# A change to a kernel

A Trainium2 kernel in raw Bass. Each change is traced through the code before it is run; then its result is given, and at the end why.

## The inputs

From the reference program:

~~~python
D_MODEL = 1024
BATCH = 1
SEQ = 256
DEPTH = 2
HEAD_DIM = 64
N_HEADS = D_MODEL // HEAD_DIM
SB_HEADS = N_HEADS // 4
DIL_HEADS = N_HEADS - SB_HEADS
DIL_PATTERNS = ((128, 1), (512, 4), (2048, 16))
DIL_GROUP_HEADS = DIL_HEADS // len(DIL_PATTERNS)
OUT_WIDTH = (SB_HEADS + DIL_GROUP_HEADS) * HEAD_DIM
BLOCK = 128
N_BUCKETS = 32
MAX_DISTANCE = 2048
D_FF = 2816
RWKV_HEAD = 64
RWKV_HEADS = D_MODEL // RWKV_HEAD
D_DECAY_LORA = 64
D_AAA_LORA = 64
D_GATE_LORA = 160
NORM_EPS = 1e-6
GN_EPS = 64e-5
NEG_INF = -1e30
N_EVEN = (DEPTH + 1) // 2
N_ODD = DEPTH // 2
GRID_W = 64
CTX_LEN = 256
Q_BLOCK = 128
ROPE_THETA = 10000.0
EPS = 1e-6
N_MOD = 6
N_BRANCH = 3
CONV_DIM = 512
CONV_WIDTH = 31
MLA_HEADS = 8
MLA_Q_RANK = 384
MLA_KV_RANK = 256
MLA_NOPE = 64
MLA_ROPE = 32
MLA_V = 64
MLA_QK = MLA_NOPE + MLA_ROPE
GQA_HEADS = 8
GQA_KV_HEADS = 2
GQA_HEAD_DIM = 64
GQA_GROUP = GQA_HEADS // GQA_KV_HEADS
FFN_CONV_WIDTH = 3
MLA_SCALE = MLA_QK ** -0.5
def setup_inputs(seed=0):
    out = dict(first_inputs(seed))
    for name, value in second_inputs(seed + 1).items():
        if name != "x":
            out[name + "_2"] = value
    return out
def setup_inputs(seed=0):
    import zlib
    import numpy as np
    out = dict(_drawn_inputs(seed))
    spreads = {}
    factors = {'attn_q_norm': 7.578,
     'attn_k_norm': 7.41,
     'rw_w1': 8.0,
     'rw_w2': 8.0,
     'rw_a1': 3.104,
     'rw_a2': 3.08,
     'rw_kk': 5.546,
     'rw_lnx_g': 2.925,
     'rw_lnx_b': 8.0,
     'ctx_2': 4.494,
     'b_mod_2': 5.698,
     'g_norm1_2': 8.0,
     'g_norm2_2': 3.517,
     'b_gate_2': 8.0,
     'conv_dw_b_2': 8.0,
     'conv_ln_g_2': 8.0,
     'conv_ln_b_2': 8.0,
     'g_q_a_2': 8.0,
     'w_q_b_2': 3.815,
     'g_kv_a_2': 8.0,
     'g_mla_q_2': 8.0,
     'g_mla_k_2': 8.0,
     'g_gqa_q_2': 8.0,
     'g_gqa_k_2': 8.0,
     'ffn_dw_b_2': 8.0}
    for name, (base, spread) in spreads.items():
        noise = np.random.default_rng([zlib.crc32(name.encode()), seed]).standard_normal(out[name].shape)
        drawn = base * np.exp(spread * noise) if base else spread * noise
        out[name] = __import__('jax').numpy.asarray(drawn.astype(out[name].dtype))
    for name, factor in factors.items():
        out[name] = (out[name] * factor).astype(out[name].dtype)
    return out
~~~

## The kernel

This version passes the check below. Parts that the changes do not touch are left out, as marked.

~~~python
from contextlib import ExitStack
import concourse.bass as bass
import concourse.mybir as mybir
import numpy as np
F32 = mybir.dt.float32
F32R = mybir.dt.float32r
BF16 = mybir.dt.bfloat16
ALU = mybir.AluOpType
ACT = mybir.ActivationFunctionType
AX_X = mybir.AxisListType.X
P = 128
D = 1024
# ... lines 13 to 17 left out
FPAIRS = FF // 256
# ... lines 19 to 21 left out
SB_HEADS, DIL_HEADS, GROUP = 4, 12, 4
# ... lines 23 to 25 left out
CONV, TAPS = 512, 31
QR, KVR = 384, 256
MH, NOPE, ROPE, QK = 8, 64, 32, 96
GH, GKV = 8, 2
DEPTH = 2
ROPE_COLS = 2 * P + 4 * S
FTILES = 3 * FPAIRS
MOD_GROUP = 3
MOD_GROUPS = DEPTH * 48 // MOD_GROUP
MOD_FFNS = 4
MOD_ROUNDS = MOD_GROUPS // MOD_FFNS
QUARTERS = 4
RING = 3
BLOCKS = 16
TILE = BLOCKS * P
# ... lines 41 to 46 left out
VCOL = {}
# ... lines 48 to 53 left out
CCOL = {}
# ... lines 55 to 60 left out
def dilated_valid(head, dist):
    group = head // GROUP
# ... lines 63 to 125 left out
SPLIT_AT = 18920
STREAM_H_AT = 29416
ARENA = STREAM_H_AT + KT * S
HALF = TILE // 2
class Link:
    def __init__(self, eng, sem):
        self.eng, self.sem, self.n, self.loop = eng, sem, 0, 0
    def mark(self, ins):
        ins.then_inc(self.sem, 1)
        self.n += 1
    def wait(self):
        self.eng.wait_ge(self.sem, self.loop + self.n)
# ... lines 138 to 142 left out
        self.pe, self.ring, self.loaded, self.freed, self.n = pe, ring, loaded, freed, 0
        self.pending = False
    def take(self, blocks=1):
# ... lines 146 to 157 left out
def build(nc, d, out, ffn_tiles, stream_tiles):
    tiles = d["weights"].shape[0]
    ctx = ExitStack()
    with ctx:
        def sb(name, cols, dt=F32, parts=P):
            return ctx.enter_context(nc.sbuf_tensor(name, [parts, cols], dt))
        def sem(name):
            return ctx.enter_context(nc.semaphore(name))
        ring = ctx.enter_context(nc.sbuf_tensor("ring", [P, RING, TILE], F32))
# ... lines 167 to 169 left out
        half_parts = ctx.enter_context(nc.sbuf_tensor("half_parts", [P, 3, 2, HALF], F32R))
# ... lines 171 to 182 left out
        w_parts = parts("w_parts", SPLIT_AT, 2, 2, TILE)
# ... lines 184 to 251 left out
        mod_w = [carve(4096, MOD_GROUP, D), carve(11752, MOD_GROUP, D)]
        cond_row = [carve(7168, D), carve(17896, D)]
# ... lines 254 to 258 left out
        mod = [vec[:, VCOL["mod"] + 96 * l:VCOL["mod"] + 96 * l + 96].rearrange("p (m c) -> p m c", c=2) for l in range(DEPTH)]
# ... lines 260 to 262 left out
        rope = carve(10472, ROPE_COLS)
# ... lines 264 to 282 left out
        std_m = carve(6264, MH, S)
        prob = carve(5240, 2, 2, 512)
        pT = [carve(7288, 2 * NT, S), glu_gate]
        STREAMS = [dict(i=0, x=cx, cond=1, layer=0, slot=0, rope=False, full=True, ready="c_ready", need=0),
# ... lines 287 to 290 left out
        FULL = {0: 0, 1: 1, 3: 2}
# ... lines 292 to 304 left out
        loaded = [sem(f"tile_loaded{i}") for i in range(RING)]
        mod_in = [sem(f"mod_loaded{i}") for i in range(2)]
        NAMES = """freed const_loaded x_loaded zero_set pe_step act_step dve_step pool_step
            sq_ready ss_ready std_ready h_ready x_ready gate_ready up_ready gate_used act_ready down_done bank_done h_scaled
            mm_ready mm_evac proj_ready bias_in bias_mm bias_row bias_out bias_ready flip_ready flip_used
            v_ready v_evac qk_sq qk_ss qk_std qk_normed sb_z sb_abs sb_log sb_sp sb_cum sb_arg sb_w sb_o merged_ready
# ... lines 311 to 317 stand in the diff
        block = ctx.enter_context(nc.Block())
        @block.sync
        def _(sp):
# ... lines 321 to 323 left out
            for t in range(RING):
                sp.dma_start(ring[:, t, :], d["weights"][t]).then_inc(loaded[t], 16)
            rounds = tiles // RING
            with sp.Fori(1, rounds) as r:
                for t in range(RING):
                    sp.wait_ge(s["freed"], (r - 1) * RING + t + 1)
                    sp.dma_start(ring[:, t, :], d["weights"][bass.ds(r * RING + t, 1)].rearrange("a p n -> (a p) n"))\
                      .then_inc(loaded[t], 16)
            for t in range(rounds * RING, tiles):
                sp.wait_ge(s["freed"], t - RING + 1)
                sp.dma_start(ring[:, t % RING, :], d["weights"][t]).then_inc(loaded[t % RING], 16)
            sp.wait_ge(s["x_ready"], 10 * QUARTERS)
            sp.dma_start(out.rearrange("p (k t) -> p k t", k=KT), x[:]).then_inc(s["out_done"], 16)
            sp.wait_ge(s["out_done"], 16)
        @block.gpsimd
# ... lines 339 to 381 stand in the diff
            pool.dma_start(one_hot, d["one_hot"]).then_inc(s["bias_in"], 16)
            pool.dma_start(dmask, d["dmask"]).then_inc(s["bias_in"], 16)
            pool.dma_start(sbc, d["sbc"]).then_inc(s["bias_in"], 16)
# ... lines 385 to 387 left out
            pool.dma_start(flipped, bass.AP(scratch, 0, [[1, P], [384, DIL_HEADS], [1, S]])).then_inc(s["bias_ready"], 16)
# ... lines 389 to 394 left out
            for c in range(NT):
                for l in range(6):
                    for b in range(NB):
# ... lines 398 to 401 left out
                        at = CCOL["levels_t"] + l * P
# ... lines 403 to 410 left out
            ffn(3)
            def gated_channels(t):
                edge = TAPS // 2
                pool.wait_ge(s["mm_evac"], t["mm"] + 11)
                link.mark(nc.gpsimd.memset(glu[:, :, 0:edge], 0.0))
# ... lines 416 to 436 stand in the diff
            mm_n = [0]
            def norm(n):
                for k in range(KT):
                    if k % 2 == 0:
                        pe.wait_ge(s["sq_ready"], QUARTERS * n + k // 2 + 1)
# ... lines 442 to 461 left out
            def ffn(n, h_need):
                base, t0, u0 = n * FPAIRS, ffn_tiles[n], n * FTILES
                assert w.n == t0 * BLOCKS
                pe.wait_ge(s["std_ready"], h_need)
# ... lines 466 to 482 stand in the diff
                            if m == k == 0:
# ... lines 484 to 491 stand in the diff
                            if m == 0 and k % 2 == 0:
                                pe.wait_ge(s["h_high"], QUARTERS * n + k // 2 + 1)
# ... lines 494 to 500 stand in the diff
                            if m == 0 and k % 2 == 0:
                                pe.wait_ge(s["h_low"], QUARTERS * n + k // 2 + 1)
# ... lines 503 to 511 stand in the diff
                                                act_parts[:, buf, 0, cols], act_parts[:, buf, 1, cols], False, last and r == 1)
                            if r == m == 0:
                                first.then_inc(s["freed"], 1)
                            if last and r == 1 and m % 2 == 1 and m < KT - 1:
# ... lines 516 to 531 left out
            def attention(h_need):
                pe.wait_ge(s["h_ready"], QUARTERS * h_need)
# ... lines 534 to 594 left out
                def turn(j):
                    pe.wait_ge(s["dl_p"], j + 1)
                    for g in range(3):
                        for c in range(3):
                            cols = slice(c * P, (c + 1) * P)
# ... lines 600 to 766 left out
            halves = [0]
            def split_block():
                opens = w.n % (BLOCKS // 2) == 0
# ... lines 770 to 775 left out
                high, low = [half_parts[:, (halves[0] - 1) % 3, part, b:b + P] for part in range(2)]
# ... lines 777 to 785 left out
            def split_one(blocks):
                pe.wait_ge(s["mm_evac"], mm_n[0] - 3)
                for m in blocks:
                    for k in range(KT):
                        high, low, opens = split_block()
# ... lines 791 to 797 left out
            def split_opening(i):
                for m in range(2):
# ... lines 800 to 802 left out
                    blocks = [split_block() for _ in range(KT)]
# ... lines 804 to 818 left out
            def stream(t):
                i, full, slot = t["i"], t["full"], t["slot"]
                flat = lambda v: v.rearrange("p a b -> p (a b)")
# ... lines 822 to 993 left out
        def _(actv):
# ... lines 995 to 997 left out
            def norm(n, src, need):
                count = need[1]
                for p in range(QUARTERS):
                    if need[0] in (s["x_ready"], s["c_ready"]):
                        actv.wait_ge(need[0], QUARTERS * (count - 1) + p + 1)
# ... lines 1003 to 1006 left out
                a(std[:, 0, 0:S], ps[:, 4, 0:S], ACT.Sqrt, bias=NORM_EPS, scale=1.0 / D).then_inc(s["std_ready"], 1)
            def shifted_high(n, l, cond, at, high, ready):
                for q in range(QUARTERS):
                    actv.wait_ge(s["h_scaled"], QUARTERS * (n - 6) + q + 1)
                    for k in (2 * q, 2 * q + 1):
                        ins = a(high[:, k, :], h[:, k, :], ACT.Identity, bias=mod[l][:, at + k, cond:cond + 1])
                    ins.then_inc(s[ready], 1)
            def splitter(n):
                t0 = ffn_tiles[n]
                def high(t, i=0):
                    at, to = (t0 + t) % RING, (t0 + t) % 2
# ... lines 1018 to 1024 stand in the diff
                    high(0)
                def begin(h_need):
                    for q in range(QUARTERS):
                        actv.wait_ge(s["h_ready"], QUARTERS * (h_need - 1) + q + 1)
                        a(h_parts[:, 0, 2 * q:2 * q + 2, :], h[:, 2 * q:2 * q + 2, :], ACT.Copy).then_inc(s["h_high"], 1)
                    high(1)
                return high, high_first, begin
            def ffn(n, h_need):
                base = n * FPAIRS
                high, _, begin = splitter(n)
                def step(j, buf, i, t, tiles=3, first=False):
                    actv.wait_ge(s["gate_ready"], base + j + 1)
                    if not first:
                        actv.wait_ge(s["act_ready"], base + j - 1)
                    a(silu_g[:, buf, :], ps[:, 2 * buf, :], ACT.Silu).then_inc(s["gate_used"], 1)
                    for k in range(tiles):
                        high(t + k, i)
                begin(h_need)
                step(0, 0, 0, 2, tiles=2, first=True)
                actv.wait_ge(s["cond_in"], 32 * (n + 1))
                a(cond_row[0], cond_row[0], ACT.Silu)
                a(cond_row[1], cond_row[1], ACT.Silu).then_inc(s["cond_ready"], 1)
                step(1, 1, 0, 4, first=True)
                with actv.Fori(1, (FPAIRS - 1) // 2) as i:
                    for half in range(2):
                        step(2 * i + half, half, i, 1 + 3 * half)
                step(FPAIRS - 1, 0, 0, FTILES - 2, tiles=2)
# ... lines 1052 to 1166 left out
            def conv_ffn(n, t):
                base, at = n * FPAIRS, (n - 4) * FPAIRS
                high, _, _ = splitter(n)
                def step(j, buf, i, t, first=False):
                    def side_out(side, need, done):
                        actv.wait_ge(s[need], base + j + 1)
                        a(gp[buf][:, 2 * side:2 * side + 2, 1:S + 1], ps[:, 2 * buf + side, :].rearrange("p (m t) -> p m t", m=2),
                          ACT.Copy).then_inc(s[done], 1)
# ... lines 1175 to 1182 stand in the diff
                    a(silu_g[:, buf, :], tc[buf][:, 0:2, :].rearrange("p m t -> p (m t)"), ACT.Silu).then_inc(s["silu_ready"], 1)
# ... lines 1184 to 1191 stand in the diff
                high(6)
                with actv.Fori(1, (FPAIRS - 1) // 2) as i:
                    for half in range(2):
                        step(2 * i + half, half, i, 1 + 3 * half)
                        high(2 + 3 * half, i)
                        high(3 + 3 * half, i)
                step(FPAIRS - 1, 0, 0, FTILES - 2)
                high(FTILES - 1)
            halves = [0]
            def high_halves(t, upto):
                while halves[0] < t["half"] + upto:
                    u = halves[0]
                    tile, half = divmod(t["halves"][u - t["half"]], 2)
                    tile += stream_tiles[t["i"]]
                    actv.wait_ge(loaded[tile % RING], 16 * (tile // RING + 1))
                    if u >= 3:
                        actv.wait_ge(s["half_used"], u - 1)
                    a(half_parts[:, u % 3, 0, :], ring[:, tile % RING, half * HALF:(half + 1) * HALF], ACT.Copy).then_inc(s["half_high"], 1)
                    halves[0] += 1
# ... lines 1211 to 1214 left out
            def stream(t):
# ... lines 1216 to 1244 left out
                evac(k_g[:, slot:slot + S], cols=slice(0, S), fold=0, square=sq_g[:, 4, :], squared="in_sq")
                ahead(t)
                actv.wait_ge(s["mm_ready"], mm_n[0] + 1)
                a(v_g[:, slot // P:slot // P + NT, :], ps[:, mm_n[0] % 4, :].rearrange("p (m t) -> p m t", m=2)[:, :, 0:P], ACT.Copy)\
                    .then_inc(s["mm_evac"], 1)
                mm_n[0] += 1
# ... lines 1251 to 1256 stand in the diff
                if full:
                    root(stds[:, 1, :], ps[:, 4, S:2 * S], QR)
                    root(stds[:, 2:6, :].rearrange("p m t -> p (m t)"), ps[:, 5:7, :].rearrange("p b t -> p (b t)"), HD)
                root(stds[:, 6, :], ps[:, 7, 0:S], HD).then_inc(s["in_std"], 1)
                if full:
                    evac(glu[:, 0:2, TAPS // 2:TAPS // 2 + S])
# ... lines 1263 to 1272 left out
                def merge_gates(first, count):
                    for m in range(2 * first, 2 * (first + count)):
                        evac(gates[:, m, :], ACT.Sigmoid, bias=V("b_gate", 24 * l + m), cols=slice((m % 2) * S, (m % 2 + 1) * S), fold=0,
                             last=m % 2 == 1)
                std_flat, sums = std_m[0:QK].rearrange("p m t -> p (m t)"), ps[0:QK, 4:8, :].rearrange("p b t -> p (b t)")
                if full:
# ... lines 1279 to 1281 left out
                    actv.wait_ge(s["in_normed"], 2 * i + 2)
                    root(std_flat, sums, QK).then_inc(s["mq_std"], 1)
                actv.wait_ge(s["mm_evac"], mm_n[0] if not full else mm_n[0] - 2)
                a(sq[0:QK], k_m[0:QK, :, slot:slot + S], ACT.Square).then_inc(s["mk_sq"], 1)
# ... lines 1286 to 1288 left out
                else:
                    actv.wait_ge(s["in_normed"], 2 * i + 2)
                actv.wait_ge(s["mk_ss"], i + 1)
                root(std_flat, sums, QK).then_inc(s["mk_std"], 1)
                if full:
                    merge_gates(4, 8)
                    actv.wait_ge(s["glu_gated"], n + 1)
# ... lines 1296 to 1315 left out
                actv.wait_ge(s["glu_ss"], n + 1)
                root(std[:, 0, 0:S], ps[:, 5, 0:S], CONV).then_inc(s["glu_std"], 1)
                actv.wait_ge(s["glu_norm"], n + 1)
                for k in range(4):
                    ins = a(conv[:, k, :], conv[:, k, :], ACT.Silu, bias=V("conv_ln_b", 4 * l + k))
                ins.then_inc(s["glu_out"], 1)
# ... lines 1322 to 1336 left out
            high_first(2, s["freed"], ffn_tiles[2] - 1)
            norm(3, x[:], (s["x_ready"], 3))
            ffn(2, 4)
            norm(4, x[:], (s["x_ready"], 4))
            rwkv()
            high_first(3, s["y_ready"], 4)
            norm(5, x[:], (s["x_ready"], 5))
            ffn(3, 6)
# ... lines 1345 to 1352 stand in the diff
        def _(dve):
            link = Link(dve, s["dve_step"])
            tt, ts, stt = nc.vector.tensor_tensor, nc.vector.tensor_scalar, nc.vector.scalar_tensor_tensor
            def norm(n, src, gain):
                dve.wait_ge(s["std_ready"], n + 1)
                link(nc.vector.reciprocal(rstd[:, 0, 0:S], std[:, 0, 0:S]))
# ... lines 1359 to 1362 left out
            def splitter(n):
                t0, u0 = ffn_tiles[n], n * FTILES
                def minus(out, whole, high):
# ... lines 1366 to 1373 stand in the diff
                        dve.wait_ge(s["h_high"], QUARTERS * n + q + 1)
                        minus(h_parts[:, 1, ks, :], h[:, ks, :], h_parts[:, 0, ks, :]).then_inc(s["h_low"], 1)
                    low(1)
                def activation(j, buf, gate, up, first):
                    whole = act[:, buf].rearrange("p r t -> p (r t)")
# ... lines 1379 to 1382 left out
                    minus(act_parts[:, buf, 1, :], whole, act_parts[:, buf, 0, :]).then_inc(s["act_ready"], 1)
# ... lines 1384 to 1386 left out
            def shifted_low(l, cond, at, high, low, need, count, ready):
                for q in range(QUARTERS):
                    dve.wait_ge(s[need], QUARTERS * count + q + 1)
# ... lines 1390 to 1393 left out
            def ffn(n, then=None):
                base = n * FPAIRS
                low, begin, activation = splitter(n)
                def modulate_tile(i, half, q):
                    if q == 0:
                        dve.wait_ge(mod_in[half], 16 * (n * MOD_ROUNDS // 2 + i))
                        if half == 1:
                            dve.wait_ge(s["mod_used"], n * MOD_ROUNDS + 2 * i - 1)
                    for c, into in enumerate((mod_prod[:, q, :], mod_w[half][:, q, :])):
                        at = MOD_GROUP * half + q
                        ins = nc.vector.tensor_tensor_reduce(into, mod_w[half][:, q, :], cond_row[c], 1.0, 0.0, ALU.mult, ALU.add,
                                                             mod_part[:, at, c:c + 1])
# ... lines 1406 to 1424 stand in the diff
                dve.wait_ge(s["cond_ready"], n + 1)
                rounds, before = (FPAIRS - 1) // 2 - 1, link.n
                with dve.Fori(1, rounds + 1) as i:
# ... lines 1428 to 1430 left out
                    dve.wait_ge(s["mod_used"], n * MOD_ROUNDS + 2 * i)
                    at = VCOL["mod"] + 4 * MOD_GROUP * (n * MOD_ROUNDS // 2 + i - 1)
                    sums = vec[:, bass.ds(at, 4 * MOD_GROUP)]
                    tt(sums, sums, mod_part.rearrange("p m c -> p (m c)"), ALU.add).then_inc(s["mod_done"], 1)
                    dve.wait_ge(s["mod_done"], n * MOD_ROUNDS // 2 + i)
# ... lines 1436 to 1440 left out
                for b in range(4):
# ... lines 1442 to 1446 left out
                    stt(out=xb, in0=ps[:, 4 + b, :], scalar=0.5, in1=xb, op0=ALU.mult, op1=ALU.add).then_inc(s["x_ready"], 1)
            def add_projection(n):
                for p in range(4):
                    dve.wait_ge(s["proj_ready"], 4 * n + p + 1)
                    xb = x[:, 2 * p:2 * p + 2, :].rearrange("p m t -> p (m t)")
                    tt(xb, xb, ps[:, p, :], ALU.add).then_inc(s["x_ready"], 1)
# ... lines 1453 to 1456 left out
            def attention(mm0):
                keep = sbc[:, 0:SBW]
                neg = sbc[:, SBW:2 * SBW]
                flat = lambda v: v.rearrange("p a b -> p (a b)")
# ... lines 1461 to 1508 left out
            def rwkv(mm0):
                flat = lambda v: v.rearrange("p a b -> p (a b)")
# ... lines 1511 to 1630 left out
            def conv_ffn(n, t):
                base, at, l = n * FPAIRS, (n - 4) * FPAIRS, t["layer"]
                xb, cond = t["x"], t["cond"]
# ... lines 1634 to 1636 left out
                low, _, activation = splitter(n)
                def step(j, buf, i, t, first=False):
                    def taps(side):
                        for tap, q in [(tap, 2 * side + m) for tap in range(3) for m in range(2)]:
                            f = (22 if q < 2 else 0) + 2 * j + q % 2
                            src = gp[buf][:, q, tap:tap + S]
                            if tap == 0:
                                link.mark(ts(tc[buf][:, q, :], src, col(f + w_at), col(f + b_at), ALU.mult, ALU.add))
                                continue
                            dve.wait_ge(link.sem, link.loop + link.n - 1 + (q % 2 if tap == 2 else 0))
                            ins = stt(out=tc[buf][:, q, :], in0=src, scalar=col(f + w_at + 44 * tap), in1=tc[buf][:, q, :],
                                      op0=ALU.mult, op1=ALU.add)
                            if tap == 1:
                                link.mark(ins)
                            else:
# ... lines 1652 to 1662 stand in the diff
                    if t + 2 < FTILES:
                        low(t + 2, i)
                shifted_low(l, cond, 24, h_parts[:, 0], h_parts[:, 1], "h_high", n, "h_low")
                low(1)
                step(0, 0, 0, 1, first=True)
                step(1, 1, 0, 4, first=True)
                rounds, before = (FPAIRS - 1) // 2 - 1, link.n
                with dve.Fori(1, rounds + 1) as i:
                    link.loop = (i - 1) * 20
                    for half in range(2):
                        step(2 * i + half, half, i, 1 + 3 * half)
# ... lines 1674 to 1679 stand in the diff
                    elif m % 2 == 0:
                        dve.wait_ge(s["bank_done"], 3 * n + m // 2 + 1)
                    ins = stt(out=xb[:, m, :], in0=ps[:, 4 + m // 2, (m % 2) * S:(m % 2 + 1) * S], scalar=mod[l][:, 40 + m, cond:cond + 1],
# ... lines 1683 to 1701 stand in the diff
                    ins = scale(kva[:, k, :], V("g_kv_a", 2 * l + k), stds[:, 0, :])
                ins.then_inc(s["in_normed"], 1)
                gqa = stds[:, 2 if full else 6:7, :]
                link(nc.vector.reciprocal(flat(gqa), flat(gqa)))
                if full:
# ... lines 1707 to 1714 stand in the diff
                                link.mark(ts(conv[:, b, :], src, wt, V("conv_b", 4 * l + b), ALU.mult, ALU.add))
                                continue
                            dve.wait_ge(link.sem, link.n - len(blocks) + 1 + (blocks.index(b) if tap == TAPS - 1 else 0))
                            ins = stt(out=conv[:, b, :], in0=src, scalar=wt, in1=conv[:, b, :], op0=ALU.mult, op1=ALU.add)
                            if tap == TAPS - 1:
                                ins.then_inc(s["glu_in"], 1)
                            else:
                                link.mark(ins)
# ... lines 1723 to 1737 stand in the diff
                if t["rope"]:
                    over = lambda v, parts, n: v[0:parts].unsqueeze(1).broadcast_to((parts, n, S))
# ... lines 1740 to 1765 stand in the diff
                    if j >= 2:
                        dve.wait_ge(s["at_e"], base + j - 1)
                    link(nc.vector.tensor_reduce(nmax[:, j % 2, :], ps[:, 2 * (j % 2):2 * (j % 2) + 2, 0:keys], AX_X, ALU.max))
                    ts(nmax[:, j % 2, :], nmax[:, j % 2, :], -(QK ** -0.5 if j < MH else HD ** -0.5), None, ALU.mult).then_inc(s["at_max"], 1)
                row_max(0)
                for j in range(HEADS):
# ... lines 1772 to 1778 left out
                    if j in (MH, HEADS - 1):
                        dve.wait_ge(s["at_o"], base + (MH if j == MH else HEADS))
                        nc.vector.tensor_copy(flat(o_m if j == MH else o_g), ps[:, 6:8, :].rearrange("p b t -> p (b t)")).then_inc(s["at_out"], 1)
                dve.wait_ge(s["glu_sum"], n + 1)
                for b in range(4):
                    link.mark(stt(out=conv[:, b, :], in0=ps[:, 4, 0:S], scalar=-1.0 / CONV, in1=conv[:, b, :], op0=ALU.mult, op1=ALU.add))
                link.wait()
                tt(flat(sq[:, 0:4, :]), flat(conv), flat(conv), ALU.mult).then_inc(s["glu_sq"], 1)
                for at_b, b in enumerate((1, 2, 0)):
                    for p in range(4):
                        at = mm + 33 + 4 * at_b + p
                        dve.wait_ge(s["mm_ready"], at + 1)
                        g, o = flat(gates[:, 8 * b + 2 * p:8 * b + 2 * p + 2, :]), flat(branches[:, 2 * p:2 * p + 2, :])
                        if at_b == 0:
                            tt(o, ps[:, at % 4, :], g, ALU.mult).then_inc(s["mm_evac"], 1)
                            continue
                        tt(g, ps[:, at % 4, :], g, ALU.mult).then_inc(s["mm_evac"], 1)
                        dve.wait_ge(s["mm_evac"], at + 1)
                        if at_b == 2:
                            link.wait()
                        link.mark(tt(o, o, g, ALU.add))
                    if at_b == 0:
                        dve.wait_ge(s["glu_std"], n + 1)
# ... lines 1802 to 1804 left out
                        ins.then_inc(s["glu_norm"], 1)
                link.wait()
# ... lines 1807 to 1824 left out
            ffn(1, then=lambda: first_low(2))
            norm(3, x, lambda k: V("ffn_norm", 2 * KT + k))
            ffn(2)
# ... lines 1828 to 1834 stand in the diff
                    open_stream(t)
                stream(t, t["mm"])
# ... lines 1837 to 1851 left out
def stream_blocks(a, l, full):
    cuts, at = {}, 0
# ... lines 1854 to 1873 left out
def pack_weights(a):
    out, ffn_tiles, stream_tiles = [], [], []
    def at_ffn():
        ffn_tiles.append(sum(len(b) for b in out) // BLOCKS)
    def ffn(l, i):
        at_ffn()
        return ffn_blocks(a["ffn_w_gate"][l, i], a["ffn_w_up"][l, i], a["ffn_w_down"][l, i])
# ... lines 1881 to 1892 left out
    for l, full in ((0, True), (0, True), (1, False), (1, True)):
        stream_tiles.append(sum(len(b) for b in out) // BLOCKS)
# ... lines 1895 to 1922 left out
def kernel(**inputs):
# ... lines 1924 to 1928 left out
    weights, ffn_tiles, stream_tiles = pack_weights(a)
# ... lines 1930 to 1940 left out
~~~

## The check

Each version is built for the chip and then run in the instruction-level simulator with its race detector on. The run must end, and the outputs must be finite and agree with the reference within bounds. A version can fail by a data race, a semaphore race, a deadlock, NaN or inf, wrong values, a read of memory that it has not written, or a refusal by the build. The simulator fills memory that was never written with NaN and refuses most reads of bytes that still belong to an earlier tile.

## Change 1, to the kernel above

~~~diff
--- before.py
+++ after.py
@@ -311,7 +311,7 @@
             dl_s dl_max dl_e dl_p dl_t dl_pt dl_o out_done
             mix_ready rw_pow rw_decay rw_sq rw_ss rw_sqrt rw_rk rw_bs rw_scaled rw_turn rw_turned rwA rwA_evac am_ready inv_B inv_Bs inv_C inv_T
             rw_kr_scaled rw_v_turned gn_mean gn_normed gn_affine y_ready rw_x rw_xs rw_u rw_us rw_y rw_s rw_ys rw_s0 gn_sum gn_sq gn_ss gn_std
-            ctx_in c_ready cond_in cond_ready mod_used mod_done w_high w_low_front w_low_back h_high h_low half_high half_low half_used stream_h_high stream_h_low up_used conv_done silu_ready in_sq in_ss in_std in_normed glu_gated glu_in glu_sum glu_sq glu_ss glu_std glu_norm glu_out
+            ctx_in c_ready cond_in cond_ready mod_used mod_done w_high w_low h_high h_low half_high half_low half_used stream_h_high stream_h_low up_used conv_done silu_ready in_sq in_ss in_std in_normed glu_gated glu_in glu_sum glu_sq glu_ss glu_std glu_norm glu_out
             mq_sq mq_ss mq_std mq_normed mk_sq mk_ss mk_std mk_normed rot_m_done rot_used roped at_s at_max at_e at_p at_t at_pt at_o at_out""".split()
         sems = {n: sem(n) for n in NAMES}
         s = sems
@@ -339,43 +339,18 @@
         def _(pool):
             nc.gpsimd.memset(zero_row[:], 0.0).then_inc(s["zero_set"], 1)
             def ffn(n):
-                t0, u0 = ffn_tiles[n], n * FTILES
-                def low(t, i=0):
-                    at = (t0 + t) % RING
-                    pool.wait_ge(s["w_high"], 2 * (u0 + t) + 1 + 12 * i)
-                    nc.gpsimd.tensor_tensor(w_parts[:, (t0 + t) % 2, 1, TILE // 2:], ring[:, at, TILE // 2:], w_parts[:, (t0 + t) % 2, 0, TILE // 2:],
-                                            ALU.subtract).then_inc(s["w_low_back"], 1)
-                def load_group(g):
-                    b = g % 2 if isinstance(g, int) else None
-                    pool.dma_start(mod_w[b].rearrange("p n k -> p (n k)"), d["mod_weights"][n * MOD_ROUNDS + g]).then_inc(mod_in[b], 16)
-                def round_of_tiles(i, last=False):
-                    for half in range(2):
-                        for t in range(3):
-                            low(8 + 3 * half + t, i)
-                        if n < MOD_FFNS and not last:
-                            pool.wait_ge(s["mod_used"], n * MOD_ROUNDS + 2 * i + half + 1)
-                            group = n * MOD_ROUNDS + 2 * i + half + 2
-                            pool.dma_start(mod_w[half].rearrange("p n k -> p (n k)"),
-                                           d["mod_weights"][bass.ds(group, 1)].rearrange("a p n -> (a p) n")).then_inc(mod_in[half], 16)
-                low(0)
                 if n == MOD_FFNS - 1:
                     pool.wait_ge(s["x_ready"], 5 * QUARTERS)
                     pool.dma_start(cx.rearrange("p k t -> p (k t)"), d["ctx"]).then_inc(s["ctx_in"], 16)
                     pool.dma_start(rope, d["rope"]).then_inc(s["ctx_in"], 16)
-                if n < MOD_FFNS:
-                    if n:
-                        pool.wait_ge(s["x_ready"], (0, 2, 3, 5)[n] * QUARTERS)
-                    for c in range(2):
-                        pool.dma_start(cond_row[c], d["cond"][:, c * D:(c + 1) * D].broadcast_to((P, D))).then_inc(s["cond_in"], 16)
-                    for g in range(2):
-                        load_group(g)
-                for t in range(1, 8):
-                    low(t)
-                rounds = (FTILES - 9) // 6
-                with pool.Fori(0, rounds - 1) as i:
-                    round_of_tiles(i)
-                round_of_tiles(rounds - 1, last=True)
-                low(FTILES - 1)
+                if n:
+                    pool.wait_ge(s["x_ready"], (0, 2, 3, 5)[n] * QUARTERS)
+                for c in range(2):
+                    pool.dma_start(cond_row[c], d["cond"][:, c * D:(c + 1) * D].broadcast_to((P, D))).then_inc(s["cond_in"], 16)
+                for g in range(MOD_ROUNDS):
+                    if g >= 2:
+                        pool.wait_ge(s["mod_used"], n * MOD_ROUNDS + g - 1)
+                    pool.dma_start(mod_w[g % 2].rearrange("p n k -> p (n k)"), d["mod_weights"][n * MOD_ROUNDS + g]).then_inc(mod_in[g % 2], 16)
             ffn(0)
             pool.wait_ge(s["x_ready"], QUARTERS)
             pool.dma_start(rel, d["rel_bias"]).then_inc(s["bias_in"], 16)
@@ -416,21 +391,9 @@
                 link.mark(nc.gpsimd.memset(glu[:, :, edge + S:S + 2 * edge], 0.0))
                 link.wait()
                 nc.gpsimd.tensor_tensor(glu[:, :, edge:edge + S], glu[:, :, edge:edge + S], glu_gate, ALU.mult).then_inc(s["glu_gated"], 1)
-            def low_halves(t, which):
-                for v in which:
-                    tile, half = divmod(t["halves"][v], 2)
-                    u = t["half"] + v
-                    pool.wait_ge(s["half_high"], u + 1)
-                    nc.gpsimd.tensor_tensor(half_parts[:, u % 3, 1, :], ring[:, (stream_tiles[t["i"]] + tile) % RING, half * HALF:(half + 1) * HALF],
-                                            half_parts[:, u % 3, 0, :], ALU.subtract).then_inc(s["half_low"], 1)
             for t in STREAMS:
                 if t["full"]:
-                    low_halves(t, range(20))
                     gated_channels(t)
-                    low_halves(t, range(20, 44))
-                    ffn(4 + FULL[t["i"]])
-                else:
-                    low_halves(t, range(5))
         @block.tensor
         def _(pe):
             w = Weights(pe, ring, loaded, s["freed"])
@@ -466,17 +429,16 @@
                 pe.wait_ge(s["zero_set"], 1)
                 for bank in range(4, 8):
                     pe.matmul(ps[:, bank, :], zero_row[:, 0:P], zero_row[:], start=True, stop=False, skip_group_check=True)
-                def arrived(t, i):
-                    pe.wait_ge(s["w_low_front"], u0 + t + 1 + 6 * i)
-                    pe.wait_ge(s["w_low_back"], u0 + t + 1 + 6 * i)
+                def arrived(t, i, half):
+                    pe.wait_ge(s["w_low"], 2 * (u0 + t) + half + 1 + 12 * i)
                 def product(t, b, into, high, low, start, stop):
                     wh, wl = [w_parts[:, (t0 + t) % 2, part, b * P:(b + 1) * P] for part in range(2)]
                     first = pe.matmul(into, wh, high, start=start, stop=False, skip_group_check=True)
                     pe.matmul(into, wh, low, start=False, stop=False, skip_group_check=True)
                     return first, pe.matmul(into, wl, high, start=False, stop=stop, skip_group_check=True)
                 def project(t, i, bank):
-                    arrived(t, i)
                     for m in range(2):
+                        arrived(t, i, m)
                         for k in range(KT):
                             first, mm = product(t, m * KT + k, ps[:, bank, m * S:(m + 1) * S], h_parts[:, 0, k, :], h_parts[:, 1, k, :],
                                                 k == 0, k == KT - 1)
@@ -484,8 +446,8 @@
                                 first.then_inc(s["freed"], 1)
                     return mm
                 def first_gate():
-                    pe.wait_ge(s["w_high"], 2 * u0 + 2)
                     for m in range(2):
+                        pe.wait_ge(s["w_high"], 2 * u0 + m + 1)
                         into = ps[:, 0, m * S:(m + 1) * S]
                         part = lambda which, k: w_parts[:, t0 % 2, which, (m * KT + k) * P:(m * KT + k + 1) * P]
                         for k in range(KT):
@@ -494,7 +456,7 @@
                             mm = pe.matmul(into, part(0, k), h_parts[:, 0, k, :], start=(k == 0), stop=False, skip_group_check=True)
                             if m == k == 0 and t0:
                                 mm.then_inc(s["freed"], 1)
-                        arrived(0, 0)
+                        arrived(0, 0, m)
                         for k in range(KT):
                             pe.matmul(into, part(1, k), h_parts[:, 0, k, :], start=False, stop=False, skip_group_check=True)
                         for k in range(KT):
@@ -503,9 +465,9 @@
                             mm = pe.matmul(into, part(0, k), h_parts[:, 1, k, :], start=False, stop=(k == KT - 1), skip_group_check=True)
                     return mm
                 def down(t, i, buf, j, last=False):
-                    arrived(t, i)
                     pe.wait_ge(s["act_ready"], base + j + 1)
                     for r in range(2):
+                        arrived(t, i, r)
                         cols = slice(r * S, (r + 1) * S)
                         for m in range(KT):
                             first, mm = product(t, r * KT + m, ps[:, 4 + m // 2, (m % 2) * S:(m % 2 + 1) * S],
@@ -1018,7 +980,7 @@
                     actv.wait_ge(loaded[at], 16 * ((t0 + t) // RING + 1) + 16 * (6 // RING) * i)
                     if t >= 2:
                         actv.wait_ge(s["freed"], t0 + t - 1 + 6 * i)
-                    for cols in (slice(TILE // 2, TILE), slice(0, TILE // 2)):
+                    for cols in (slice(0, TILE // 2), slice(TILE // 2, TILE)):
                         a(w_parts[:, to, 0, cols], ring[:, at, cols], ACT.Copy).then_inc(s["w_high"], 1)
                 def high_first(sem, count):
                     actv.wait_ge(sem, count)
@@ -1175,8 +1137,7 @@
                     if not first:
                         actv.wait_ge(s["conv_done"], 4 * (at + j - 1))
                     side_out(0, "gate_ready", "gate_used")
-                    if t is not None:
-                        high(t, i)
+                    high(t, i)
                     actv.wait_ge(s["conv_done"], 4 * (at + j) + 2)
                     if not first:
                         actv.wait_ge(s["act_ready"], base + j - 1)
@@ -1184,8 +1145,7 @@
                     side_out(1, "up_ready", "up_used")
                 shifted_high(NORMS[t["i"]] + 1, t["layer"], t["cond"], 24, h_parts[:, 0], "h_high")
                 high(1)
-                step(0, 0, 0, None, first=True)
-                high(2)
+                step(0, 0, 0, 2, first=True)
                 high(3)
                 step(1, 1, 0, 4, first=True)
                 high(5)
@@ -1251,6 +1211,8 @@
                 if full:
                     evac(glu_gate[:, 0:2, :], ACT.Sigmoid)
                     evac(glu_gate[:, 2:4, :], ACT.Sigmoid)
+                if full:
+                    high_halves(t, 19)
                 actv.wait_ge(s["in_ss"], i + 1)
                 root = lambda dst, src, n: a(dst, src, ACT.Sqrt, bias=NORM_EPS, scale=1.0 / n)
                 root(stds[:, 0, :], ps[:, 4, 0:S], KVR)
@@ -1345,8 +1307,8 @@
             for t in STREAMS:
                 if t["i"] in (0, 1, 2):
                     actv.wait_ge(*((s["x_ready"], 6 * QUARTERS), (s["c_ready"], 2 * QUARTERS), (s["x_ready"], 8 * QUARTERS))[t["i"]])
+                high_halves(t, 2)
                 norm(NORMS[t["i"]], t["x"], (s[t["ready"]], t["need"]) if t["need"] else (s["ctx_in"], 32))
-                high_halves(t, 2)
                 shifted_high(NORMS[t["i"]], t["layer"], t["cond"], 0, stream_high, "stream_h_high")
                 stream(t)
         @block.vector
@@ -1366,8 +1328,10 @@
                     return stt(out=out, in0=whole, scalar=1.0, in1=high, op0=ALU.mult, op1=ALU.subtract)
                 def low(t, i=0):
                     at, to = (t0 + t) % RING, (t0 + t) % 2
-                    dve.wait_ge(s["w_high"], 2 * (u0 + t) + 2 + 12 * i)
-                    minus(w_parts[:, to, 1, 0:TILE // 2], ring[:, at, 0:TILE // 2], w_parts[:, to, 0, 0:TILE // 2]).then_inc(s["w_low_front"], 1)
+                    for half in range(2):
+                        cols = slice(half * TILE // 2, (half + 1) * TILE // 2)
+                        dve.wait_ge(s["w_high"], 2 * (u0 + t) + half + 1 + 12 * i)
+                        minus(w_parts[:, to, 1, cols], ring[:, at, cols], w_parts[:, to, 0, cols]).then_inc(s["w_low"], 1)
                 def begin():
                     for q in range(QUARTERS):
                         ks = slice(2 * q, 2 * q + 2)
@@ -1406,19 +1370,21 @@
                     if q == MOD_GROUP - 1:
                         ins.then_inc(s["mod_used"], 1)
                 def step(j, buf, i, t, first=False, mod=False):
+                    opens = first and t == 1
                     if mod:
                         modulate_tile(i, buf, 0)
-                    if not first or t > 1:
-                        low(t, i)
+                    low(2 if opens else t, i)
                     dve.wait_ge(s["gate_used"], base + j + 1)
                     dve.wait_ge(s["up_ready"], base + j + 1)
                     activation(j, buf, silu_g[:, buf, :], ps[:, 2 * buf + 1, :], first)
-                    low(t + 1, i)
+                    if not opens:
+                        low(t + 1, i)
                     if mod:
                         modulate_tile(i, buf, 1)
-                        modulate_tile(i, buf, 2)
                     if t + 2 < FTILES:
                         low(t + 2, i)
+                    if mod:
+                        modulate_tile(i, buf, 2)
                 begin()
                 step(0, 0, 0, 1, first=True)
                 step(1, 1, 0, 4, first=True)
@@ -1652,11 +1618,12 @@
                                 ins.then_inc(s["conv_done"], 1)
                     dve.wait_ge(s["gate_used"], base + j + 1)
                     taps(0)
-                    if not first or t > 1:
-                        low(t, i)
+                    opens = first and t == 1
+                    low(2 if opens else t, i)
                     dve.wait_ge(s["up_used"], at + j + 1)
                     taps(1)
-                    low(t + 1, i)
+                    if not opens:
+                        low(t + 1, i)
                     dve.wait_ge(s["silu_ready"], at + j + 1)
                     dve.wait_ge(s["conv_done"], 4 * (at + j) + 4)
                     activation(j, buf, silu_g[:, buf, :], tc[buf][:, 2:4, :].rearrange("p r t -> p (r t)"), first)
@@ -1674,6 +1641,8 @@
                 link.loop = 0
                 link.n = before + 20 * rounds
                 step(FPAIRS - 1, 0, 0, FTILES - 2)
+                if t["i"] < 3:
+                    lows(STREAMS[t["i"] + 1], 2)
                 for m in range(KT):
                     if m == KT - 2:
                         dve.wait_ge(s["down_done"], base + FPAIRS)
@@ -1683,19 +1652,29 @@
                               in1=xb[:, m, :], op0=ALU.mult, op1=ALU.add)
                     if m % 2 == 1:
                         ins.then_inc(s[t["ready"]], 1)
+            halves = [0]
+            def lows(t, upto):
+                while halves[0] < t["half"] + upto:
+                    u = halves[0]
+                    tile, half = divmod(t["halves"][u - t["half"]], 2)
+                    dve.wait_ge(s["half_high"], u + 1)
+                    stt(out=half_parts[:, u % 3, 1, :], in0=ring[:, (stream_tiles[t["i"]] + tile) % RING, half * HALF:(half + 1) * HALF], scalar=1.0,
+                        in1=half_parts[:, u % 3, 0, :], op0=ALU.mult, op1=ALU.subtract).then_inc(s["half_low"], 1)
+                    halves[0] += 1
             def open_stream(t):
                 mod_norm(NORMS[t["i"]], t["x"], "g_norm1", t["layer"], t["cond"], 0)
                 shifted_low(t["layer"], t["cond"], 0, stream_high, stream_low, "stream_h_high", t["i"], "stream_h_low")
             def stream(t, mm):
                 i, full, slot, l = t["i"], t["full"], t["slot"], t["layer"]
                 flat = lambda v: v.rearrange("p a b -> p (a b)")
-                last = 7 if full else 4
                 key = k_g[:, slot:slot + S]
+                lows(t, 19 if full else 5)
                 dve.wait_ge(s["in_std"], i + 1)
                 scale = lambda v, g, r: stt(out=v, in0=v, scalar=g, in1=r, op0=ALU.mult, op1=ALU.mult)
                 low_rank = stds[:, 0:2 if full else 1, :]
                 link(nc.vector.reciprocal(flat(low_rank), flat(low_rank)))
                 if full:
+                    lows(t, 20)
                     for k in range(3):
                         scale(qa[:, k, :], V("g_q_a", 3 * l + k), stds[:, 1, :])
                 for k in range(2):
@@ -1707,8 +1686,8 @@
                     scale(flat(q_g), V("g_gqa_q", l), flat(stds[:, 2:6, :]))
                 scale(key, V("g_gqa_k", l), stds[:, 6, :]).then_inc(s["in_normed"], 1)
                 qf, kf = flat(q_m[0:QK]), k_m[0:QK, :, slot:slot + S]
-                def depthwise_conv(blocks):
-                    for tap in range(TAPS):
+                def depthwise_conv(blocks, taps=range(TAPS)):
+                    for tap in taps:
                         for b in blocks:
                             wt, src = V("conv_w", (TAPS * l + tap) * 4 + b), glu[:, b, tap:tap + S]
                             if tap == 0:
@@ -1723,15 +1702,26 @@
                 if full:
                     n = FULL[i]
                     dve.wait_ge(s["glu_gated"], n + 1)
-                    depthwise_conv((0, 1, 2))
+                    for part, upto in ((range(10), 22), (range(10, 18), 23), (range(18, 25), 24), (range(25, TAPS), 25)):
+                        depthwise_conv((0, 1, 2), part)
+                        lows(t, upto)
                     dve.wait_ge(s["mq_std"], n + 1)
                     dve.wait_ge(s["mm_evac"], mm + 15)
-                    link(nc.vector.reciprocal(flat(std_m[0:QK]), flat(std_m[0:QK])))
+                    for c in range(4):
+                        link.mark(nc.vector.reciprocal(flat(std_m[0:QK, 2 * c:2 * c + 2]), flat(std_m[0:QK, 2 * c:2 * c + 2])))
+                        if c < 3:
+                            lows(t, 26 + c)
+                    link.wait()
                     scale(qf, V("g_mla_q", l)[0:QK], flat(std_m[0:QK])).then_inc(s["mq_normed"], 1)
                 dve.wait_ge(s["mk_std"], i + 1)
                 if not full:
+                    lows(STREAMS[i + 1], 2)
                     open_stream(STREAMS[i + 1])
-                link(nc.vector.reciprocal(flat(std_m[0:QK]), flat(std_m[0:QK])))
+                for c in range(4):
+                    link.mark(nc.vector.reciprocal(flat(std_m[0:QK, 2 * c:2 * c + 2]), flat(std_m[0:QK, 2 * c:2 * c + 2])))
+                    if full:
+                        lows(t, 29 + c)
+                link.wait()
                 scale(kf, V("g_mla_k", l)[0:QK], std_m[0:QK]).then_inc(s["mk_normed"], 1)
                 if not full:
                     return
@@ -1740,26 +1730,40 @@
                     fold = lambda v: v.rearrange("p b (m t) -> p (b m) t", m=2)
                     dve.wait_ge(s["rot_m_done"], 3 * l + 1)
                     tt(sq[0:QK], fold(ps[0:QK, 4:8, :]), over(sin_m, QK, MH), ALU.mult).then_inc(s["rot_used"], 1)
+                    lows(t, 33)
                     link(tt(q_m[0:QK], q_m[0:QK], over(cos_m, QK, MH), ALU.mult))
+                    lows(t, 34)
                     dve.wait_ge(s["rot_used"], 2 * l + 1)
                     link(tt(qf, qf, flat(sq[0:QK]), ALU.add))
-                    depthwise_conv((3,))
+                    lows(t, 35)
+                    depthwise_conv((3,), range(7))
+                    lows(t, 36)
+                    depthwise_conv((3,), range(7, TAPS))
                     dve.wait_ge(s["rot_m_done"], 3 * l + 2)
                     tt(sq[0:QK], fold(ps[0:QK, 4:8, :]), over(sin_m, QK, MH), ALU.mult).then_inc(s["rot_used"], 1)
+                    lows(t, 37)
                     dve.wait_ge(s["mk_normed"], i + 1)
                     link(tt(kf, kf, over(cos_m, QK, MH), ALU.mult))
+                    lows(t, 38)
                     dve.wait_ge(s["rot_used"], 2 * l + 2)
                     tt(kf, kf, sq[0:QK], ALU.add)
+                    lows(t, 40)
                     dve.wait_ge(s["rot_m_done"], 3 * l + 3)
                     link.mark(tt(sq_g[:, 0:4, :], fold(ps[:, 4:6, :]), over(sin_g, P, 4), ALU.mult))
+                    lows(t, 41)
                     link.mark(tt(sq_g[:, 4, :], ps[:, 6, 0:S], sin_g, ALU.mult))
                     link.mark(tt(q_g, q_g, over(cos_g, P, 4), ALU.mult))
+                    lows(t, 42)
                     link(tt(key, key, cos_g, ALU.mult))
                     tt(flat(q_g), flat(q_g), flat(sq_g[:, 0:4, :]), ALU.add)
                     tt(key, key, sq_g[:, 4, :], ALU.add)
+                    lows(t, 44)
+                else:
+                    for c in range(8):
+                        depthwise_conv((3,), range(4 * c, min(4 * c + 4, TAPS)))
+                        lows(t, 33 + c)
+                    lows(t, 44)
                 nc.vector.memset(rden, 0.0).then_inc(s["roped"], 1)
-                if not t["rope"]:
-                    depthwise_conv((3,))
                 keys, base = slot + S, HEADS * n
                 def row_max(j):
                     dve.wait_ge(s["at_s"], base + j + 1)
@@ -1828,7 +1832,7 @@
             norm(4, x, lambda k: V("mix_norm", KT + k))
             rwkv(8)
             norm(5, x, lambda k: V("ffn_norm", 3 * KT + k))
-            ffn(3)
+            ffn(3, then=lambda: lows(STREAMS[0], 2))
             dve.wait_ge(s["ctx_in"], 32)
             for t in STREAMS:
                 if t["i"] < 3:
~~~

### Trace

1. Hunks in order.
- NAMES: `w_low_front` and `w_low_back` are merged into `w_low`.
- GpSimd `ffn`: its `low` subtractions go. Only the `cond_row`, `mod_w`, `cx` and `rope` loads remain, with `mod_used` waits.
- GpSimd `low_halves` and its `ffn(4 + ...)` call are removed.
- PE: `arrived` takes a half, and `first_gate` waits `w_high` per half.
- ACT `high`: the two column halves are issued front first.
- ACT `conv_ffn`: `high(2)` moves inside step 0.
- ACT stream: a `high_halves(t, 19)` is added before `in_ss`, and `high_halves(t, 2)` moves ahead of `norm`.
- DVE `low`: it now covers both halves of a tile and increments `w_low` twice.
- DVE `step` of both FFNs: low(2) is taken in step 0.
- DVE `conv_ffn` tail, `stream` and `ffn(3)`: `lows` calls on `half_parts[.., 1, ..]` wait `half_high` and increment `half_low`.

2. Weight tiles: does DVE produce each low exactly once and in order? FPAIRS is 11, so FTILES is 33.
- `begin` ends with low(1). Step 0 (t=1, `opens`) does 2, then skips t+1, then 3. Step 1 does 4, 5, 6.
- Loop trip i=1 does 7..9 and 10..12, and trip i=4 does 25..30. The last step (t=31) does 31 and 32, and `t + 2 < FTILES` stops 33.
- Each tile adds two to `w_low`, and `arrived` waits `2*(u0+t)+half+1+12*i`, which is six tiles per trip.
- The production of low(0) is on left-out lines, but the sequence from 1 on is gapless.

3. Which half does a `w_high` count name? ACT now issues front, then back. DVE waits `2*(u0+t)+half+1` and `first_gate` waits `2*u0+m+1`. Blocks `m*KT+k` with m=0 are the front half. These agree.

4. Can low(2) in step 0 block DVE before its activation? ACT does Silu, increments `gate_used`, then runs high(2), which waits `freed >= t0+1`, meaning tile 1 has been opened. Tile 1 needs only low(1), which `begin` has already issued. In `conv_ffn`, high(2) follows `side_out(0)`, and DVE needs it after `taps(0)`. It does not depend on the second taps. No cycle arises here.

5. GpSimd loads: group g fills buffer g%2 after `mod_used >= n*MOD_ROUNDS + g - 1`, so group g-2 has been used. For g=2 that is one past the stage base. `MOD_ROUNDS` is 32/4 = 8, and groups 0..7 are loaded once each. This is consistent with the DVE waits `16*(n*MOD_ROUNDS//2 + i)`.

6. `half_parts` slots: may DVE overwrite a low slot that PE still reads? `lows` waits `half_high >= u+1`. ACT raised that only after `half_used >= u-1`, which guards the slot for both parts. Operands are plain SBUF F32/F32R tensors for `scalar_tensor_tensor`, the same form as `minus`. No race is visible.

7. Inside a full stream: ACT reaches `high_halves(t, 19)` after the glu_gate evacuations. Half 18 needs 17 openings, that is halves 0..16, whose lows DVE has issued by the end of `lows(t, 19)`, before it waits `in_std`. The PE ordering between is partly left out. Nothing printed makes these two wait on one another.

8. Cross-stage calls: what must ACT have passed before the first two halves of a stream exist? ACT's loop is:
`actv.wait_ge(*((s["x_ready"], 6 * QUARTERS), (s["c_ready"], 2 * QUARTERS), (s["x_ready"], 8 * QUARTERS))[t["i"]])`
and only then `high_halves(t, 2)`. So stream 0's `half_high` requires `x_ready >= 24`, stream 1's requires `c_ready >= 8`, and stream 2's requires `x_ready >= 32`. The move put `high_halves` ahead of `norm`, but it remains behind this wait.

9. When does DVE reach those counts? Take stream 0 finishing. The DVE `conv_ffn` tail now reads: last `step`, then `if t["i"] < 3: lows(STREAMS[t["i"] + 1], 2)`, then the `for m in range(KT)` loop whose odd m do `ins.then_inc(s[t["ready"]], 1)`.
- For stream 0, `ready` is `c_ready`. The loop adds four, at m = 1, 3, 5, 7.
- The target of 8 is two rounds of four. The first can only be the branch merge of stream 0 (its lines are left out), and the second is this loop.
- The parallel x chain confirms the unit. SP's final wait is `10 * QUARTERS`: six from the four FFNs, attention and rwkv, then two each for streams 1 and 3.

10. Follow it. DVE stands in `lows(STREAMS[1], 2)` at `dve.wait_ge(s["half_high"], u + 1)` with u = STREAMS[1]["half"]. The only printed increment of `half_high` is in ACT's `high_halves`, for that u in stream 1's iteration. `ahead(t)` of stream 0 is left out, but its argument is stream 0, and the bound `t["half"] + upto` is stream 0's. ACT waits `c_ready >= 8`, and the count stands at 4. The missing four increments are behind DVE's blocked wait in its own in-order queue. Neither can advance.

11. Does the same happen earlier? `ffn(3, then=lambda: lows(STREAMS[0], 2))` waits for half 0 of stream 0, which ACT issues after `x_ready >= 24`. After `ffn(3)` begins, `x_ready` is 20, since GpSimd waits `5 * QUARTERS` for that stage. The four remaining increments come from the `for b in range(4)` loop, whose `stt(...).then_inc(s["x_ready"], 1)` is the last statement of DVE `ffn`. The call of `then` is on a left-out line, but every left-out line of `ffn` stands before that last statement. So if `then` is called before or within the loop, the 24th increment sits behind it. The existing `first_low(2)` use met no such wait, because its `high_first` counterpart waits `freed`. The first stall is therefore already at the end of `ffn(3)`.

12. Could another engine supply the counts? The printed `x_ready` and `c_ready` increments are DVE residual updates only. GpSimd, PE and SP merely wait on `x_ready`. Nothing printed breaks the cycle.

13. The non-full case: `lows(STREAMS[i + 1], 2)` after `mk_std` in stream 2 looks alike. Stream 3 is not in `(0, 1, 2)`, so ACT has no leading wait and the halves arrive. That call closes. The other cross-stage calls do not.

14. Weighing: the reordered FFN lows and the slot reuse hold up. The hoisted `lows` before the residual updates form a cycle with ACT's unmoved `x_ready`/`c_ready` waits. It holds on every schedule and is met first at the end of `ffn(3)`, otherwise at the end of stream 0's `conv_ffn`. The forecast is a hang between DVE and ACT.

Verdict before the run: it deadlocks (chance of passing: 4 in 100).

### Result

The version deadlocked.

~~~text
DeadlockException: Deadlock detected!
simulate(): machine quiescent with 53 timeline(s) still parked — deadlock:
  core 0 I-11392: parked on SemWait { wait: SyncWait { sync_type: semaphore, id: 117, ant_name: Some("x_ready"), wait_mode: sem_ge_imm, wait_value: Some(24), wait_reg: None }, receive_overhead_ns: 4 }
  core 0 I-14442: parked on SemWait { wait: SyncWait { sync_type: semaphore, id: 204, ant_name: Some("half_high"), wait_mode: sem_ge_imm, wait_value: Some(1), wait_reg: None }, receive_overhead_ns: 7 }
  core 0 I-18061: parked on SemWait { wait: SyncWait { sync_type: semaphore, id: 105, ant_name: Some("freed"), wait_mode: sem_ge_reg, wait_value: None, wait_reg: Some("SP_tmp_72") }, receive_overhead_ns: 0 }
  core 0 I-310: parked on SemWait { wait: SyncWait { sync_type: semaphore, id: 126, ant_name: Some("mm_evac"), wait_mode: sem_ge_imm, wait_value: Some(46), wait_reg: None }, receive_overhead_ns: 35 }
[cut]
~~~

## Trying a fix

Steps 8 to 11 found this fault. ACT's wait for `x_ready` 24 is parked, as is DVE's for `half_high` 1, half 0 of stream 0. Steps 9 and 10 give the repeats before streams 1 and 2. The halves must precede ACT's wait to keep DVE's hoist; the message is cut.

~~~diff
--- before.py
+++ after.py
@@ -1306,7 +1306,7 @@
             ffn(3, 6)
             for t in STREAMS:
+                high_halves(t, 2)
                 if t["i"] in (0, 1, 2):
                     actv.wait_ge(*((s["x_ready"], 6 * QUARTERS), (s["c_ready"], 2 * QUARTERS), (s["x_ready"], 8 * QUARTERS))[t["i"]])
-                high_halves(t, 2)
                 norm(NORMS[t["i"]], t["x"], (s[t["ready"]], t["need"]) if t["need"] else (s["ctx_in"], 32))
                 shifted_high(NORMS[t["i"]], t["layer"], t["cond"], 0, stream_high, "stream_h_high")
~~~

The first two halves now wait only for `loaded` and `half_used`, which need no residual update: DVE gets its halves, then raises the ready counts. `norm` keeps its guard. `half_parts` is a tensor of its own, so the earlier write likely meets no other user. The larger risk is a second deadlock inside a full stream, where DVE's new `lows` bounds must match ACT's left-out `ahead` calls. A pass is still more likely than not. Chance of passing: 74 in 100.

The patched version passed the check.

The pass confirms that moving ACT's halves ahead of the wait ends the deadlock; the patched version was not run on a chip. The patch cures the fault: it adds no wait, and `norm` stays behind its guard. DVE's hoist and the rest of the change are kept. One line serves streams 0, 1 and 2, so no other place needs mending. The forecast guessed at left-out lines on `half_parts` and `ahead`; no fault showed there.

## Why change 1 failed

A wait placed ahead of its queue's own increments can be met only if the producer needs none of those increments first. The rule comes from the code; the Trainium skill's hang-debugging page names unsatisfiable semaphore waits as a cause of hangs.

Before the change `high_halves(t, 2)` also stood behind ACT's wait, but the matching `half_high` waits were in GpSimd's `low_halves`, so DVE could still add its residual. A chip would hang as well (not run).

The trace in hindsight. Step 11 decided it, and the result settles the point that it left conditional on a left-out line: `then` runs before the last residual increment of `ffn(3)`. Steps 8 to 10 give the like cycle for stream 1, and the same lines give one for stream 2; the failing run reached neither, and the patched version passes both places. Step 13 holds: stream 3 has no leading wait. Steps 2, 7 and 9 also leaned on unprinted lines (low(0), PE's order, the branch merge). Recounted: 33 tiles, 8 groups per stage, and half 18 needing 17 openings.

To carry over. When work that waits on another engine moves into a queue ahead of that queue's own increments, check whether the producer waits for those increments, directly or through another engine, before it issues the awaited work, and do so at each such place.
